# A change to a kernel

A Trainium2 kernel in raw Bass. Each change is traced through the code before it is run; then its result is given, and at the end why.

## The inputs

From the reference program:

~~~python
D_MODEL = 1024
BATCH = 1
SEQ = 2048
DEPTH = 1
CHUNK = 64
Q_BLOCK = 128
EPS = 1e-6
MLA_HEADS = 8
MLA_NOPE = 64
MLA_ROPE = 32
MLA_V = 64
MLA_QK = MLA_NOPE + MLA_ROPE
Q_LORA = 768
KV_LORA = 256
ROPE_THETA = 10000.0
MLA_WIDTH = MLA_HEADS * MLA_V
HG_HEADS = 8
HG_DK = 64
HG_DV = 64
HG_KEY_WIDTH = HG_HEADS * HG_DK
HG_WIDTH = HG_HEADS * HG_DV
HG_BLOCK = 32
N_BRANCH = 2
IN_SPLITS = (Q_LORA, KV_LORA, MLA_ROPE, MLA_WIDTH,
             HG_KEY_WIDTH, HG_KEY_WIDTH, HG_WIDTH, HG_WIDTH,
             N_BRANCH * D_MODEL)
D_IN = sum(IN_SPLITS)
kernel_name = "hybrid_mla_hgrn2_gated_merge"
_drawn_inputs = setup_inputs
def setup_inputs(seed: int = 0) -> dict:
    key = jax.random.key(seed)
    ks = jax.random.split(key, 14)
    def nrm(k, shape, fan_in):
        return jax.random.normal(k, shape, jnp.float32) * (fan_in ** -0.5)
    def gain(k, shape):
        return 1.0 + 0.02 * jax.random.normal(k, shape, jnp.float32)
    return {
        "x": jax.random.normal(ks[0], (BATCH, SEQ, D_MODEL), jnp.float32),
        "g_pre": gain(ks[1], (DEPTH, D_MODEL)),
        "w_in": nrm(ks[2], (DEPTH, D_MODEL, D_IN), D_MODEL),
        "b_gate": 0.01 * jax.random.normal(ks[3], (DEPTH, N_BRANCH * D_MODEL), jnp.float32),
        "g_q": gain(ks[4], (DEPTH, Q_LORA)),
        "w_uq": nrm(ks[5], (DEPTH, Q_LORA, MLA_HEADS * MLA_QK), Q_LORA),
        "g_kv": gain(ks[6], (DEPTH, KV_LORA)),
        "w_ukv": nrm(ks[7], (DEPTH, KV_LORA, MLA_HEADS * (MLA_NOPE + MLA_V)), KV_LORA),
        "lb_logits": 0.1 * jax.random.normal(ks[8], (DEPTH + 1, HG_KEY_WIDTH), jnp.float32),
        "g_hgrn": gain(ks[9], (DEPTH, HG_DV)),
        "w_branch_a": nrm(ks[10], (DEPTH, MLA_WIDTH, D_MODEL), MLA_WIDTH),
        "w_branch_b": nrm(ks[11], (DEPTH, HG_WIDTH, D_MODEL), HG_WIDTH),
        "w_out": nrm(ks[12], (DEPTH, D_MODEL, D_MODEL), D_MODEL),
        "g_post": gain(ks[13], (DEPTH, D_MODEL)),
    }
def setup_inputs(seed=0):
    import zlib
    import numpy as np
    out = dict(_drawn_inputs(seed))
    spreads = {}
    factors = {'b_gate': 8.0, 'g_q': 8.0, 'g_kv': 8.0, 'g_hgrn': 3.768, 'g_post': 3.88}
    for name, (base, spread) in spreads.items():
        noise = np.random.default_rng([zlib.crc32(name.encode()), seed]).standard_normal(out[name].shape)
        drawn = base * np.exp(spread * noise) if base else spread * noise
        out[name] = __import__('jax').numpy.asarray(drawn.astype(out[name].dtype))
    for name, factor in factors.items():
        out[name] = (out[name] * factor).astype(out[name].dtype)
    return out
~~~

## The kernel

This version passes the check below. Parts that the changes do not touch are left out, as marked.

~~~python
import numpy as np
import concourse.bass as bass
from concourse import mybir
from contextlib import ExitStack
from collections import namedtuple
F32 = mybir.dt.float32
F32R = mybir.dt.float32r
ALU = mybir.AluOpType
ACT = mybir.ActivationFunctionType
AX = mybir.AxisListType
ds = bass.ds
P = 128
S = 2048
D = 1024
KD = D // P
TT = S // P
BLK = 512
NB = S // BLK
TPB = BLK // P
EPS = 1e-6
HEADS = 8
NOPE, ROPE, VD = 64, 32, 64
QK = NOPE + ROPE
Q_LORA, KV_LORA = 768, 256
KQ, KKV = Q_LORA // P, KV_LORA // P
# ... lines 26 to 29 left out
HG_BLOCK = 64
HG_MID = HG_BLOCK // 2
PAIRS = HEADS // 2
NCH = S // HG_BLOCK
W = HEADS * VD
# ... lines 35 to 43 left out
N_LORA = KQ + KKV
# ... lines 45 to 48 left out
N_FM = T_ML + 2 * KD
# ... lines 50 to 65 left out
KH = KD // 2
FW, TW = P, W // 2
# ... lines 68 to 79 left out
def input_projection(nc, plain_hi, plain_lo, sums_hi, sums_lo, shared, early, x, g_pre, w_in, b_gate, lb_logits, g_hgrn, ident_d, causal_d,
                     projT, gateTok, hgTok, rsRow, rsTok):
    SEQ = projection_units()
# ... lines 83 to 118 left out
    with ExitStack() as ctx:
        def sb(name, shape, dt=F32):
            return ctx.enter_context(nc.sbuf_tensor(name, shape, dt))
        def sem(name):
            sems.append(nc.alloc_semaphore(name))
            return sems[-1]
        with nc.sbuf_tensor("t_raw", [P, KD, W], F32) as t_raw, nc.sbuf_tensor("t_hi", [P, 2, KH, TW], F32R) as t_hi, \
                nc.sbuf_tensor("t_lo", [P, 2, KH, TW], F32R) as t_lo:
            pass
        with nc.sbuf_tensor("c_room", [P, 14, BLK], F32), nc.sbuf_tensor("c_sum_hi", [P, BLK], F32R) as c_sum_hi, \
                nc.sbuf_tensor("c_sum_lo", [P, BLK], F32R) as c_sum_lo:
            pass
        x_tile = sb("x_tile", [P, 2, TPB, D])
        with nc.sbuf_tensor("t_first", [P, 2, TPB * TW], F32) as t_first:
            pass
        with nc.sbuf_tensor("c_squares", [P, 2, 2, BLK], F32) as c_squares:
# ... lines 135 to 137 left out
        with nc.sbuf_tensor("t_second", [P, 2, TPB * TW], F32) as t_second:
            pass
        outs = sb("outs", [P, 4, BLK])
        gain = sb("gain", [P, KD])
# ... lines 142 to 159 left out
        ident = shared.ident
# ... lines 161 to 180 left out
        w_hi_ready = sem("w_hi_ready")
        w_ready = sem("w_ready")
        prod_done = sem("prod_done")
# ... lines 184 to 192 left out
        next_in = sem("next_in")
# ... lines 194 to 225 left out
        def slot_free(u, i):
# ... lines 227 to 237 left out
            of = {("F", "P"): (4, 5, 6, 3), ("F", "F"): (4, 5, 6, 3), ("T", "T"): (4, 5, 6, 3), ("T", "F"): (3, 3, 6, 6),
# ... lines 239 to 318 left out
        with nc.Block() as block:
            @block.sync
            def _(sp):
# ... lines 322 to 347 left out
                def load_next_constants():
                    sp.dma_start(shared.causal[:], causal_d).then_inc(next_const, 16)
                    sp.dma_start(shared.bias, b_gate.rearrange("o (k p) -> p (o k)", p=P),
                                 allow_slow_non_contiguous=True).then_inc(next_const, 16)
                    for row in range(2):
                        sp.dma_start(shared.lb_in[:, row], lb_logits[row:row + 1].rearrange("o (h p) -> p (o h)", p=P),
                                     allow_slow_non_contiguous=True).then_inc(next_const, 16)
                    sp.dma_start(shared.gain[:], g_hgrn[0:1, :].to_broadcast([P, VD])).then_inc(next_const, 16)
                def place(u, half, second):
                    p, of, n = SEQ[u]
# ... lines 358 to 368 left out
                for j in range(TPB):
                    load_x(0, j)
                    if j == 1:
                        sp.dma_start(ident[:], ident_d).then_inc(const_in, 16)
                        sp.dma_start(gain[:], g_pre.rearrange("o (k p) -> p (o k)", p=P),
                                     allow_slow_non_contiguous=True).then_inc(const_in, 16)
# ... lines 375 to 432 left out
            def _(pool):
# ... lines 434 to 437 left out
                def first_sums(u):
                    (b11, b12), (b21, b22) = raw_blocks(u)
                    n, room = 4 * sums_before(u), sum_room(u)
# ... lines 441 to 708 left out
            def _(dve):
# ... lines 710 to 732 left out
                def lo_of_operand(m):
                    u = UNIT_OF[m]
                    dve.wait_ge(w_hi_ready, m + 1)
                    if kind(u) == "R":
                        dve.tensor_tensor(rope_w[:, :, ROPE:2 * ROPE], rope_raw[:], rope_w[:, :, 0:ROPE].bitcast(F32), ALU.subtract)\
                           .then_inc(w_ready, 1)
# ... lines 739 to 742 left out
                    dve.tensor_tensor(slot_lo(u, i), operand(u, i), slot_hi(u, i).bitcast(F32), ALU.subtract).then_inc(w_ready, 1)
# ... lines 744 to 761 left out
                def combine(m):
# ... lines 763 to 767 left out
                    if kind(u) == "P":
                        if i in (1, 3):
                            dve.wait_ge(prod_done, m + 1)
# ... lines 771 to 784 left out
                    if i in (U2_AT, U3_AT, C22_AT, C21_AT, C12_AT):
                        dve.wait_ge(prod_done, m + 1)
# ... lines 787 to 872 left out
                dve.wait_ge(next_in, 80)
            @block.tensor
            def _(pe):
# ... lines 876 to 914 left out
                def plain_product(u, i):
                    p, half, second = SEQ[u][0], i // 2, i % 2
                    pe.wait_ge(w_ready, OB[u] + 2 * second + 2)
# ... lines 918 to 925 left out
                    last.then_inc(prod_done, 1)
                def product(u, i):
                    pe.wait_ge(w_ready, OB[u] + i + 1)
# ... lines 929 to 949 left out
                    last.then_inc(prod_done, 1)
# ... lines 951 to 961 left out
                def rope_products(u):
                    p = SEQ[u][0]
                    pe.wait_ge(w_ready, OB[u] + 1)
# ... lines 965 to 970 left out
                    last.then_inc(prod_done, 1)
# ... lines 972 to 994 left out
                pe.transpose(bank[0:2 * TT, 6, 0:P], c_rstd[:], ident[:]).then_inc(c_row_turned, 1)
    clear_semaphores(nc, sems)
class Shared:
    def __init__(self, nc, ctx):
        def sb(name, shape, dt=F32):
            return ctx.enter_context(nc.sbuf_tensor("shared_" + name, shape, dt))
# ... lines 1001 to 1003 left out
        self.ident = sb("ident", [P, P])
        self.causal = sb("causal", [P, P], mybir.dt.int32)
        self.gain = sb("gain", [P, VD])
        small = sb("small", [P, P // 2])
        self.bias = small[:, 0:2 * KD]
        self.lb_in = small[:, 16:16 + 2 * PAIRS].rearrange("p (r h) -> p r h", r=2)
        self.lb_tmp = small[:, 24:24 + 3 * PAIRS].rearrange("p (r h) -> p r h", r=3)
# ... lines 1011 to 1016 stand in the diff
        self.ket = self.w_hi[:, 0].rearrange("p (u k) n -> p u (k n)", u=2)
class Early:
    def __init__(self, nc, ctx):
        def sb(name, shape, dt=F32):
            return ctx.enter_context(nc.sbuf_tensor("early_" + name, shape, dt))
# ... lines 1022 to 1034 left out
class Recurrence:
    def __init__(self, nc, ctx):
        CPB = BLK // HG_BLOCK
        def sb(name, shape, dt=F32):
            return ctx.enter_context(nc.sbuf_tensor("d_" + name, shape, dt))
# ... lines 1040 to 1052 left out
        self.o_sum = sb("o_sum", [P, 2, TPB, VD])
        self.inside = sb("inside", [P, BLK], mybir.dt.bfloat16)
        self.v_raw = sb("v_raw", [P, TPB, 2 * VD])
        self.v = sb("v", [P, TPB, 2, 2 * VD], F32R)
        self.mean = sb("mean", [P, 2 * TPB])
# ... lines 1058 to 1063 stand in the diff
class Small:
    def __init__(self, nc, ctx):
        def sb(name, shape, dt=F32):
            return ctx.enter_context(nc.sbuf_tensor("small_" + name, shape, dt))
        self.ident = sb("ident", [P, P])
        self.fold = sb("fold", [P, VD])
        self.early_q = sb("early_q", [P, P], F32R)
        self.late_k = sb("late_k", [P, P], F32R)
        self.mask_raw = sb("mask_raw", [P, 2, P])
        self.chunk_min = sb("chunk_min", [P, 2, NB])
        self.least = sb("least", [P, 2])
# ... lines 1075 to 1081 stand in the diff
    CPT = P // HG_BLOCK
    FIRST_PLACES = 8, 11, 11, 14, 15, (16, 16)
    PLACES = 0, 1, 1, 8, 9, (11, 12)
    HALVES = (slice(0, 64), slice(64, P))
    sems = []
    with ExitStack() as ctx:
        def sem(name):
            sems.append(nc.alloc_semaphore("d_" + name))
            return sems[-1]
        w_raw = [early.w_raw, shared.w_raw[:, 1]]
        w_hi = [early.w_hi, shared.w_hi[:, 1]]
        w_lo = [early.w_lo, shared.w_lo[:, 1]]
        q_in2, f_in2 = early.q_in, early.f_in
        v_raw = [early.v_raw, own.v_raw[:]]
        v = [early.v, own.v]
        ket = shared.ket
# ... lines 1098 to 1103 left out
        ident, causal, bias, gain, lb, span = shared.ident, shared.causal, shared.bias, shared.gain, shared.lb, shared.span
# ... lines 1105 to 1114 left out
        prod_done = sem("prod_done")
# ... lines 1116 to 1161 left out
        next_in = sem("next_in")
# ... lines 1163 to 1169 left out
        with nc.Block() as block:
            @block.sync
            def _(sp):
# ... lines 1173 to 1204 left out
                for arrived in qf_in:
                    sp.sem_inc(arrived, 32)
                for blk in range(NB):
                    unit(0, blk, blk)
# ... lines 1209 to 1214 stand in the diff
                sp.wait_ge(w_split, UNITS)
                sp.dma_start(shared.kv_weights, w_ukv.rearrange("(k p) n -> p k n", p=P)).then_inc(next_in, 16)
# ... lines 1217 to 1223 stand in the diff
                pool.memset(eps[:], EPS).then_inc(const_set, 1)
                pool.memset(masked[:], 0.0).then_inc(const_set, 1)
                pool.memset(decay[:], 0.0).then_inc(const_set, 1)
                pool.memset(states[:], 0.0).then_inc(const_set, 1)
# ... lines 1228 to 1251 left out
            def _(act):
                def logits(n, j):
                    act.wait_ge(prod_done, n * NJ + (j + 1))
# ... lines 1255 to 1262 left out
                def log_f(pair, n, u, trips):
# ... lines 1264 to 1268 left out
                    act.activation(e[:], f_in2[:, u], ACT.Ln, scale=span[:, ds(pair, 1)], bias=lb[:, ds(pair, 1)]).then_inc(ln_ready, 1)
# ... lines 1270 to 1272 left out
                def factors(n):
# ... lines 1274 to 1278 left out
                    act.activation(e[:], cum[:], ACT.Exp, scale=-1.0).then_inc(down_ready, 1)
                def round_unit(n, u):
# ... lines 1281 to 1283 left out
                    act.activation(ki[:, 0], e[:], ACT.Copy).then_inc(ki_hi, 1)
# ... lines 1285 to 1287 left out
                    act.activation(qd[:, 0], q_in2[:, u], ACT.Copy).then_inc(qd_hi, 1)
                def round_weights(n, u):
                    act.wait_ge(w_arrived[u], n * 8 + (16 - 8 * u))
                    if not is_first(n - 1):
                        act.wait_ge(prod_done, n * NJ - NJ)
                    act.activation(w_hi[u], w_raw[u], ACT.Copy).then_inc(w_hi_done, 1)
                def inverse_rms(n):
                    act.wait_ge(mean_ready, n + 1)
                    act.activation(logm[:], mean[:], ACT.Ln, bias=eps[:, 0:1], scale=1.0 / VD).then_inc(log_ready, 1)
                    act.wait_ge(log_ready, n + 1)
                    act.activation(rms[:], logm[:], ACT.Exp, scale=-0.5).then_inc(rms_ready, 1)
                def unit(pair, blk, n, more):
                    u = blk % 2
                    act.wait_ge(ket_turned, n + 1)
                    act.activation(ket[:, 0], bank[:, B_TURN[0]], ACT.Copy).then_inc(ket_hi, 1)
# ... lines 1303 to 1305 left out
                    for hh in range(2):
                        act.wait_ge(masked_ready, n * 2 + (hh + 1))
                        act.activation(a_hl[:, hh, 0], masked[:, hh], ACT.Copy).then_inc(a_hi, 1)
                    act.wait_ge(carried, n + 1)
                    for c in range(CPT):
                        act.wait_ge(updated, n * CPT + (c + 1))
                        act.activation(chunk_c(HALVES[1], c),
                                       bank[HALVES[1], B_UPD + c].rearrange("p (t h v) -> p t h v", h=2, v=VD)[:, :, 1],
                                       ACT.Copy).then_inc(upd_act, 1)
# ... lines 1315 to 1318 left out
                    act.activation(s_hl[:, :, 0], states[:, :, 1:CPB + 1].rearrange("p v c -> p c v"), ACT.Copy).then_inc(s_hi, 1)
# ... lines 1320 to 1322 left out
                    for hh in range(2):
                        act.wait_ge(o_done, n * 2 + (hh + 1))
                        act.activation(o_fm[:, hh], bank[:, B_SCORE + hh], ACT.Copy).then_inc(o_fm_ready, 1)
# ... lines 1326 to 1347 left out
            def _(dve):
# ... lines 1349 to 1377 left out
                def scaled_by_gain(n):
                    dve.wait_ge(normed, n + 1)
                    dve.wait_ge(o_stored, n * 16 + 16)
                    dve.tensor_tensor(o_out[:].rearrange("p t h n -> p h t n"), o_sum[:],
                                      gain[:].unsqueeze(1).unsqueeze(1).to_broadcast([P, 2, TPB, VD]), ALU.mult).then_inc(o_ready, 1)
# ... lines 1383 to 1439 left out
                dve.tensor_scalar(gain[:], gain[:], -1.0, None, ALU.mult).then_inc(inside_set, 1)
# ... lines 1441 to 1455 left out
            def _(pe):
# ... lines 1457 to 1493 left out
                def from_states(n):
                    pe.wait_ge(s_lo, n + 1)
                    for c in range(CPB):
                        own = slice(c * HG_BLOCK, (c + 1) * HG_BLOCK)
# ... lines 1498 to 1527 left out
                def unit(n, u, places):
                    for g in range(NJ * KD):
# ... lines 1530 to 1535 left out
                        last = three_products(pe, bank[:, j], (w_hi[u][:, k], w_lo[u][:, k]),
                                              (hT_hi[:, j, k], hT_lo[:, j, k]), k == 0, k == KD - 1)
                        if k == KD - 1:
                            last.then_inc(prod_done, 1)
# ... lines 1540 to 1545 left out
    kept = [o_stored] + stored
    clear_semaphores(nc, [x for x in sems if x not in kept])
    def outputs_stored(engine):
        engine.wait_ge(o_stored, 16 + 16 * UNITS)
        for x in stored:
# ... lines 1551 to 1557 stand in the diff
    E_LAST = E_END - Q_EV
    ROWS_BESIDE = {(1, NB - 1, i): rows for i, rows in enumerate(((0, 1), (2, 3), (4, 5), (6,), (7,), (8,)))}
    RING, OUTS, TURNED = 6, 4, 5
# ... lines 1561 to 1567 stand in the diff
    TILES = (tuple(range(KQ, N_LORA)), tuple(range(KQ)))
    N_WKV, N_WQ = 2 * KKV, 3 * KQ
    sems = []
    with ExitStack() as ctx:
        def sb(name, shape, dt=F32):
            return ctx.enter_context(nc.sbuf_tensor("b_" + name, shape, dt))
# ... lines 1574 to 1580 stand in the diff
        wk_lo = sb("wk_lo", [P, KKV, W], F32R)
        wv_hi = sb("wv_hi", [P, KKV, W], F32R)
        wv_lo = sb("wv_lo", [P, KKV, W], F32R)
        out = sb("out", [P, OUTS, 2, BLK], F32R)
        turned = sb("turned", [P, TURNED, BLK])
# ... lines 1586 to 1588 left out
        c_hi, c_lo = [], []
        for u in range(2):
            c_hi.append(sb(f"c_hi{u}", [P, N_LORA, BLK], F32R))
            c_lo.append(sb(f"c_lo{u}", [P, N_LORA, BLK], F32R))
        wq_hi = sb("wq_hi", [P, KQ, X_END], F32R)
        wq_lo = sb("wq_lo", [P, KQ, X_END], F32R)
        k_x = sb("k_x", [NB * HALF_ROPE, 2, BLK])
        k_cs = sb("k_cs", [NB * HALF_ROPE, 2, BLK])
        k_t = sb("k_t", [NB * HALF_ROPE, 2, BLK])
# ... lines 1598 to 1609 stand in the diff
        cs_in = sem("cs_in")
        k_in = sem("k_in")
        c_hi_ready = sem("c_hi_ready")
        c_ready = [sem("ckv_ready"), sem("cq_ready")]
        cs_ready = sem("cs_ready")
        prod_done = sem("prod_done")
# ... lines 1616 to 1629 left out
        def products_of(g, blk):
            return number(g, blk, EVICTIONS[g] - 1) + 1
        def bank_of(e):
            return e % RING if e < E_LAST else (0, 1, 6, 7)[(e - E_LAST) % 4]
        def turn_use(g, blk, i):
            return TURN_USES.index((g, blk, i))
# ... lines 1636 to 1672 stand in the diff
        PREPARED = [(KV, 0, 0), (KV, 0, 1)] + [job[1:] for e in NUMBERS for job in BESIDE.get(e, ()) if job[0] == "c"]
        PREPARED_AT = {c: n for n, c in enumerate(PREPARED)}
        def banks_read(pe):
            pe.wait_ge(const_in, 32)
            pe.wait_ge(turned_ready, turn_use(Q, NB - 1, Q_EV - 1) + 1)
        def sync(sp, attend):
            def load_c(blk, g):
                first, end = TILES[g][0], TILES[g][-1] + 1
                sp.dma_start(c_lo[blk % 2][:, first:end].bitcast(F32),
                             projT[first:end, :, block_cols(blk)].rearrange("k p n -> p k n")).then_inc(c_in[blk % 2][g], 16)
                load_rs(blk, g)
            def load_rs(blk, g):
                sp.dma_start(rs[:, g, blk % 2], rsRow[g:g + 1, block_cols(blk)].to_broadcast([P, BLK])).then_inc(rs_in[blk % 2][g], 16)
            def load_c_again(blk, g):
                sp.wait_ge(prod_done, products_of(g, blk - 2))
# ... lines 1688 to 1690 left out
            def store(g, blk, i):
                e, cols = number(g, blk, i), block_cols(blk)
                if g == KV and i >= V_AT:
# ... lines 1694 to 1696 left out
                for part in range(2):
                    src = out[:, e % OUTS, part].bitcast(F32)
                    if g == KV and i < V_AT:
                        dma = sp.dma_start(knT[i, part, :, cols], src)
                    elif g == KV:
                        dma = sp.dma_start(vTok[blk * TPB + i - V_AT, :, part * BLK:(part + 1) * BLK], src)
                    elif i < X_AT:
                        dma = sp.dma_start(qnT[i, part, :, cols], src)
                    else:
                        dma = sp.dma_start(qpT[part, i - X_AT, :, cols], src)
                    dma.then_inc(stored[e % OUTS], 16)
            def stored_up_to(n):
# ... lines 1709 to 1727 stand in the diff
                    store(g, blk, i)
                    if (g, blk, i) == (Q, 3, 0):
                        sp.wait_ge(w_ready, len(W_PARTS))
                        sp.wait_ge(prod_done, products_of(KV, NB - 1))
# ... lines 1732 to 1734 left out
        def gpsimd(pool, attend):
            def load_cs(blk):
                for part, row in ((0, NOPE), (1, QK + HALF_ROPE)):
                    for h in range(HEADS):
                        pool.dma_start(cos_sin[h * HALF_ROPE:(h + 1) * HALF_ROPE, part],
                                     rope_d[row:row + HALF_ROPE, block_cols(blk)]).then_inc(cs_in, 16)
            def load_k():
                for blk in range(NB):
                    to, cols = slice(blk * HALF_ROPE, (blk + 1) * HALF_ROPE), block_cols(blk)
                    for part, row in ((0, NOPE), (1, QK + HALF_ROPE)):
                        for low in range(2):
                            rows = slice(low * ROPE + part * HALF_ROPE, low * ROPE + (part + 1) * HALF_ROPE)
                            pool.dma_start((k_x, k_t)[low][to, part], projT[T_PE, rows, cols]).then_inc(k_in, 16)
                        pool.dma_start(k_cs[to, part], rope_d[row:row + HALF_ROPE, cols]).then_inc(k_in, 16)
            def store_k(y):
                pool.wait_ge(k_lo, y + 1)
                for blk in range(NB):
                    for part in range(2):
                        pool.dma_start(kpT[part, y * HALF_ROPE:(y + 1) * HALF_ROPE, block_cols(blk)],
                                     k_out[blk * HALF_ROPE:(blk + 1) * HALF_ROPE, part].bitcast(F32)).then_inc(k_stored, 16)
            def stored_up_to(n):
# ... lines 1756 to 1762 stand in the diff
            load_cs(1)
            store_k(1)
            pool.wait_ge(cs_ready, 4)
            load_cs(2)
            pool.wait_ge(w_ready, len(W_PARTS))
            pool.wait_ge(prod_done, products_of(KV, NB - 1))
# ... lines 1769 to 1772 left out
            for of in range(2):
                attend.load_first_queries(pool, of)
            pool.wait_ge(cs_ready, 6)
            load_cs(3)
            for of in range(2, NB):
                stored_up_to(number(Q, of, 0) + Q_EV)
                attend.load_first_queries(pool, of)
# ... lines 1780 to 1791 stand in the diff
            def evict(g, blk, i):
                e = number(g, blk, i)
                if e >= OUTS:
                    act.wait_ge(stored[e % OUTS], e // OUTS * 32)
                if g == KV and i >= V_AT:
                    t = blk * TPB + i - V_AT
                    act.wait_ge(const_in, 32)
                    act.wait_ge(prod_done, e + 1)
                    act.activation(out[:, e % OUTS].rearrange("p a (h c n) -> p (a h) c n", c=2, n=VD)[:, :, 0],
                                   per_head(bank[:, bank_of(e)], VD), ACT.Copy, scale=rstd[:, t:t + 1]).then_inc(v_hi, 1)
                else:
                    use = turn_use(g, blk, i)
                    act.wait_ge(turned_ready, use + 1)
                    act.activation(out[:, e % OUTS, 0], turned[:, use % TURNED], ACT.Copy).then_inc(out_hi, 1)
            def round_shared_key(y):
# ... lines 1807 to 1809 left out
                act.activation(k_out[:, 0], k_t[:, 0], ACT.Copy).then_inc(k_hi, 1)
            for m in range(KKV):
                round_weights(m)
                prepare(KV, 0, m)
            for m in range(KKV, N_WKV):
                round_weights(m)
            for g, blk in BLOCKS:
                for i in range(EVICTIONS[g]):
                    evict(g, blk, i)
                    for job in BESIDE.get((g, blk, i), ()):
# ... lines 1820 to 1827 stand in the diff
                    if (g, blk, i) in KEY_TURNS:
# ... lines 1829 to 1837 stand in the diff
                dve.wait_ge(c_hi_ready, n + 1)
                dve.tensor_tensor(c_lo[u][:, tile], raw_latents(g, blk, m), c_hi[u][:, tile].bitcast(F32), ALU.subtract)\
                   .then_inc(c_ready[g], 1)
            def scaled_table(blk):
                dve.wait_ge(cs_in, 16 * 2 * HEADS * (blk + 1))
# ... lines 1843 to 1848 left out
            def scale(g, blk, i):
                e, use = number(g, blk, i), turn_use(g, blk, i)
                dve.wait_ge(prod_done, e + 1)
# ... lines 1852 to 1865 left out
            def rotate(blk):
# ... lines 1867 to 1871 left out
                dve.wait_ge(prod_done, e1 + 1)
# ... lines 1873 to 1875 left out
                dve.wait_ge(prod_done, e2 + 1)
# ... lines 1877 to 1901 left out
            for g, blk in BLOCKS:
                for i in range(EVICTIONS[g]):
# ... lines 1904 to 1921 left out
                    for job in BESIDE.get((g, blk, i), ()):
                        if job[0] == "c":
                            prepare(*job[1:])
                        else:
                            split_weights(N_WKV + job[1])
                    for y, (of, at, _) in enumerate(KEY_TURNS):
                        if (g, blk) == (of, at) and i in (0, 2):
                            (turn_shared_key, split_shared_key)[i // 2](y)
        def tensor(pe, attend):
            def bank_read(e):
                g, blk, i = NUMBERS[e]
                if g == KV and i >= V_AT:
                    pe.wait_ge(v_lo, blk * TPB + i - V_AT + 1)
                elif i < X_AT:
                    pe.wait_ge(turned_ready, turn_use(g, blk, i) + 1)
                else:
                    pe.wait_ge(cross_ready, blk * 4 + 2 * (i - X_AT + 1))
            for g, blk in BLOCKS:
# ... lines 1940 to 1948 stand in the diff
                    if users:
                        bank_read(users[-1])
                    dst, depth = bank[:, bank_of(e)], len(TILES[g])
# ... lines 1952 to 1957 stand in the diff
                        if g == KV and i < V_AT:
                            a, b = (wk_hi[:, k, of], wk_lo[:, k, of]), (c_hi[u][:, tile], c_lo[u][:, tile])
                        elif g == KV:
                            a, b = (c_hi[u][:, tile, of], c_lo[u][:, tile, of]), (wv_hi[:, k], wv_lo[:, k])
                        else:
                            a, b = (wq_hi[:, k, of], wq_lo[:, k, of]), (c_hi[u][:, tile], c_lo[u][:, tile])
                        last = three_products(pe, dst, a, b, k == 0, k == depth - 1)
                    last.then_inc(prod_done, 1)
                    if (g, blk, i) == (Q, NB - 1, 0):
                        pe.wait_ge(turned_ready, turn_use(Q, NB - 2, X_AT - 1) + 1)
# ... lines 1968 to 1989 left out
def attention(nc, small, latent, qnT, qpT, knT, kpT, vTok, ident_d, oA):
# ... lines 1991 to 1994 left out
    TILE_AT, TILES = {}, 0
# ... lines 1996 to 2028 left out
    with ExitStack() as ctx:
        def sb(name, shape, dt=F32):
            return ctx.enter_context(nc.sbuf_tensor(name, shape, dt))
        def sem(name):
            sems.append(nc.alloc_semaphore("c_" + name))
            return sems[-1]
# ... lines 2035 to 2044 left out
        ident, fold, early_q, late_k, mask_raw = small.ident, small.fold, small.early_q, small.late_k, small.mask_raw
# ... lines 2046 to 2074 left out
        def load_first_keys(sp):
            for half in range(2):
                sp.dma_start(fold[half * VD:(half + 1) * VD, :], ident_d[0:VD, 0:VD]).then_inc(const_in, 16)
            for part in range(2):
                sp.dma_start(k_sb[0][0:NOPE, part].bitcast(F32), knT[0, part, 0:NOPE]).then_inc(first_k, 16)
        def load_first_values(sp):
            sp.dma_start(v_sb[0][:].bitcast(F32), vTok[:, :, 0:P].rearrange("t p n -> p t n")).then_inc(first_v, 16)
        def load_first_shared_key(sp):
            for part in range(2):
                sp.dma_start(k_sb[0][PE_ROWS, part].bitcast(F32), kpT[part]).then_inc(first_k, 16)
        def load_first_queries(sp, blk):
            cols = slice(blk * BLK, (blk + 1) * BLK)
            for part in range(2):
                sp.dma_start(q_sb[0][0:NOPE, part, cols].bitcast(F32), qnT[0, part, 0:NOPE, cols]).then_inc(first_q[blk], 16)
                for y in range(2):
                    sp.dma_start(q_sb[0][NOPE + y * (ROPE // 2):NOPE + (y + 1) * (ROPE // 2), part, cols].bitcast(F32),
                                 qpT[part, y, 0:ROPE // 2, cols]).then_inc(first_q[blk], 16)
# ... lines 2092 to 2148 left out
        def scores_done(engine):
            engine.wait_ge(qk_done, HEADS * CHUNKS)
        def scores_read(engine):
            engine.wait_ge(exp_done, HEADS * PIECES + 1)
        def tiles_read(engine):
            engine.wait_ge(pv_done, HEADS * TILES + 1 + RING)
        def banks_read(engine):
            engine.wait_ge(turn_read, HEADS * TURNS + 1)
            engine.wait_ge(o_copied, HEADS * NB + 1)
# ... lines 2158 to 2172 left out
        def sync(sp, output):
            for part in range(2):
                sp.dma_start(k_sb[1][PE_ROWS, part].bitcast(F32), kpT[part]).then_inc(head_in[1], 16)
            def load_head(i, u):
                for part in range(2):
# ... lines 2178 to 2180 left out
                    for y in range(2):
                        sp.dma_start(q_sb[u][NOPE + y * (ROPE // 2):NOPE + (y + 1) * (ROPE // 2), part].bitcast(F32),
                                     qpT[part, y, ds(i * ROPE + u * (ROPE // 2), ROPE // 2), :]).then_inc(head_in[u], 16)
# ... lines 2184 to 2186 left out
                sp.dma_start(v_sb[u][:].bitcast(F32),
                             vTok[:, :, ds(i * (2 * P) + u * P, P)].rearrange("t p n -> p t n")).then_inc(head_in[u], 16)
# ... lines 2189 to 2216 left out
        def scalar(act, output):
            def hi_part(h, tile):
# ... lines 2219 to 2222 left out
                act.wait_ge(pv_done, h * TILES + (at + 2))
                act.activation(pT[:, at % RING, 0, r0 * P:], turn[TURN_AT[tile] % TURN_RING][:, r0 * P:], ACT.Copy)\
                   .then_inc(hi_ready, 1)
            act.wait_ge(latent.k_stored, 16 * 4 * NB)
# ... lines 2227 to 2368 left out
def merge_and_output(nc, small, attend, x, oA, oB, gateTok, projT, w_branch_a, w_branch_b, w_out, g_post, result):
    sems = []
    with ExitStack() as ctx:
        def sb(name, shape, dt=F32):
            return ctx.enter_context(nc.sbuf_tensor("e_" + name, shape, dt))
        def sem(name):
            sems.append(nc.alloc_semaphore("e_" + name))
            return sems[-1]
# ... lines 2377 to 2379 left out
        with nc.sbuf_tensor("e_second_branch", [P, TPB, 2, BLK], F32) as second_branch:
# ... lines 2381 to 2384 left out
        with nc.sbuf_tensor("e_first_branch", [P, TPB, 2, BLK], F32) as first_branch:
# ... lines 2386 to 2393 left out
        gain = sb("gain", [P, D])
# ... lines 2395 to 2402 left out
        ident = small.ident
# ... lines 2404 to 2439 left out
        Q = 2 * TPB
# ... lines 2441 to 2481 left out
        def round_weights(act, blk, m):
# ... lines 2483 to 2485 left out
            act.activation(wb_hi[:, m % 2], wb_raw[:, m % 2], ACT.Copy).then_inc(wb_rounded, 1)
# ... lines 2487 to 2492 left out
        def round_uT(act, blk, p, br):
            for k in range(KW):
# ... lines 2495 to 2497 left out
                act.activation(uT[:, br, k, 0], bank[:, B_TURN + k], ACT.Copy).then_inc(uT_hi, 1)
# ... lines 2499 to 2529 left out
        def sync(sp):
# ... lines 2531 to 2542 left out
            sp.dma_start(gain[:], g_post[0:1, :].to_broadcast([P, D])).then_inc(const_in, 16)
# ... lines 2544 to 2597 left out
        def scalar(act):
# ... lines 2599 to 2603 left out
            def block_work(blk, more, first=False):
                for m in range(KD):
# ... lines 2606 to 2612 left out
                    act.activation(mT[m][:, 0], part_a[:], ACT.Copy).then_inc(m_hi, 1)
                    if more and m < EARLY:
                        sigmoid_of_gate(blk + 1, m)
                    if first:
                        act.wait_ge(wo_in[m % 2], 16 * (m // 2 + 1))
                        act.activation(wo_hi[:, m], y[:, m % 2], ACT.Copy).then_inc(wo_rounded, 1)
                for t in range(TPB):
# ... lines 2620 to 2627 left out
                    act.activation(std[:], ss[:, 0:1], ACT.Sqrt, bias=eps[:, 0:1], scale=1.0 / D).then_inc(std_ready, 1)
# ... lines 2629 to 2637 left out
        def vector(dve):
# ... lines 2639 to 2653 left out
            def block_work(blk, more, first=False):
# ... lines 2655 to 2672 left out
                for t in range(TPB):
# ... lines 2674 to 2678 left out
                    dve.scalar_tensor_tensor(y[:, t % 2], bank[:, PAIR_AT[slot]:PAIR_AT[slot] + 2].rearrange("p b n -> p (b n)"), rstd[:, 0:1],
                                             gain[:], ALU.mult, ALU.mult).then_inc(y_scaled, 1)
# ... lines 2681 to 2728 left out
def hybrid_mla_hgrn2_gated_merge(nc, x, g_pre, w_in, b_gate, g_q, w_uq, g_kv, w_ukv, lb_logits, g_hgrn,
# ... lines 2730 to 2732 left out
    projT = scratch("projT", N_FM, P, S)
    gateTok = scratch("gateTok", 2, TT, P, W)
    hgTok = scratch("hgTok", TT, P, W)
    qnT = scratch("qnT", PAIRS, 2, P, S)
    qpT = scratch("qpT", 2, 2, P, S)
    knT = scratch("knT", PAIRS, 2, P, S)
    kpT = scratch("kpT", 2, ROPE, S)
    vTok = scratch("vTok", TT, P, HEADS * P)
    rsRow = scratch("rsRow", 2, S)
    rsTok = scratch("rsTok", P, TT)
    oA = scratch("oA", TT, P, W)
    oB = scratch("oB", TT, P, W)
    with ExitStack() as ctx:
        plain_hi = ctx.enter_context(nc.sbuf_tensor("plain_hi", [P, 2, KD, BLK], F32R))
        plain_lo = ctx.enter_context(nc.sbuf_tensor("plain_lo", [P, 2, KD, BLK], F32R))
        with ExitStack() as room:
            own = Recurrence(nc, room)
        sums_hi = ctx.enter_context(nc.sbuf_tensor("sums_hi", [P, 4, KD // 2, BLK], F32R))
        sums_lo = ctx.enter_context(nc.sbuf_tensor("sums_lo", [P, 4, KD // 2, BLK], F32R))
# ... lines 2752 to 2766 stand in the diff
    with nc.Block() as block:
        @block.sync
        def _(sp):
            output.first_counts(sp, None, None)
            outputs_stored(sp)
            latent.sync(sp, attend)
# ... lines 2773 to 2775 left out
        def _(pool):
            attend.masks(pool)
            latent.gpsimd(pool, attend)
# ... lines 2779 to 2799 left out
    clear_semaphores(nc, recurrence_sems + latent_sems + attend_sems + output_sems)
# ... lines 2801 to 2814 left out
    data = {name: inputs[name] for name in _INS}
    data = {name: a.reshape(a.shape[-2:]) for name, a in data.items()}
# ... lines 2817 to 2827 left out
~~~

## The check

Each version is built for the chip and then run in the instruction-level simulator with its race detector on. The run must end, and the outputs must be finite and agree with the reference within bounds. A version can fail by a data race, a semaphore race, a deadlock, NaN or inf, wrong values, a read of memory that it has not written, or a refusal by the build. The simulator fills memory that was never written with NaN and refuses most reads of bytes that still belong to an earlier tile. The race detector takes semaphore waits and drains, with what follows from them, as order. Queue order serves between TensorE's matmuls and transposes, except in the row-tile case below; on another engine it does not order a compute instruction's write after an earlier compute instruction's read, whatever the distance. It also counts as data races, when nothing orders them, two engines on one PSUM bank and 32-partition quadrant, reads included; two matmuls from different row tiles of one tiling mode into one bank and quadrant; and two Pool instructions in which different Q7 cores both read or both write the same 16 partitions, the cores being counted from each operand's start partition. A wait on an engine's compute instruction covers its earlier compute instructions. Most reads of SBUF or PSUM bytes last written under another tensor's name are refused, padding included.

## Change 1, to the kernel above

~~~diff
--- before.py
+++ after.py
@@ -1011,6 +1011,7 @@
         self.lb = small[:, 36:36 + PAIRS]
         self.span = small[:, 40:40 + PAIRS]
         self.kv_gain = small[:, 44:44 + KKV]
+        self.q_gain = small[:, 46:46 + KQ]
         self.kv_weights = self.w_raw[:].rearrange("p u k n -> p u (k n)")
         self.v_raw0 = sb("v_raw0", [P, D])
         self.kv_latents = self.v_raw0[:].rearrange("p (t n) -> p t n", n=BLK)
@@ -1058,6 +1059,16 @@
         self.logm = sb("logm", [P, 2 * TPB])
         self.rms = sb("rms", [P, 2 * TPB])
         self.eps = sb("eps", [P, 1])
+        sb("pad", [P, 727])
+        self.wq_rest = sb("wq_rest", [P, KQ - 2, HEADS * QK])
+    def beside_early(self, nc, ctx):
+        def sb(name, shape, dt=F32):
+            return ctx.enter_context(nc.sbuf_tensor("d_" + name, shape, dt))
+        sb("pad0", [P, 896])
+        self.wq_two = sb("wq_two", [P, 2, HEADS * QK])
+        sb("pad1", [P, P * TPB])
+        self.next_latents = sb("next_latents", [P, KKV, BLK])
+        self.stored_from(nc, ctx)
     def stored_from(self, nc, ctx):
         self.stage = ctx.enter_context(nc.sbuf_tensor("d_stage", [P, 2, BLK], F32))
         self.o_out = ctx.enter_context(nc.sbuf_tensor("d_o_out", [P, TPB, 2, VD], F32))
@@ -1075,7 +1086,7 @@
         self.sums = sb("sums", [P, NB, TPB, 2])
         self.total = sb("total", [P, TPB])
         self.inv = sb("inv", [P, TPB])
-def merge_logits_and_recurrence(nc, hT_hi, hT_lo, shared, early, own, w_in, projT, hgTok, oB, w_ukv, g_kv):
+def merge_logits_and_recurrence(nc, hT_hi, hT_lo, shared, early, own, w_in, projT, hgTok, oB, w_ukv, g_kv, w_uq, g_q):
     UNITS = PAIRS * NB
     NJ = 2
     CPB = BLK // HG_BLOCK
@@ -1209,6 +1220,11 @@
                 with sp.Fori(1, PAIRS - 1) as pair:
                     for blk in range(NB):
                         unit(pair, blk, pair * NB + blk)
+                w_uq_v = w_uq.rearrange("(k p) n -> p k n", p=P)
+                sp.dma_start(own.wq_rest[:], w_uq_v[:, 2:]).then_inc(next_in, 16)
+                sp.dma_start(own.wq_two[:], w_uq_v[:, 0:2]).then_inc(next_in, 16)
+                sp.dma_start(own.next_latents[:], projT[KQ:N_LORA, :, BLK:2 * BLK].rearrange("k p n -> p k n")).then_inc(next_in, 16)
+                sp.dma_start(shared.q_gain, g_q.rearrange("o (k p) -> p (o k)", p=P), allow_slow_non_contiguous=True).then_inc(next_in, 16)
                 for blk in range(NB - 1):
                     unit(PAIRS - 1, blk, (PAIRS - 1) * NB + blk, True)
                 sp.dma_start(shared.kv_gain, g_kv.rearrange("o (k p) -> p (o k)", p=P), allow_slow_non_contiguous=True).then_inc(next_in, 16)
@@ -1217,7 +1233,7 @@
                 sp.dma_start(shared.kv_latents, projT[KQ:N_LORA, :, 0:BLK].rearrange("k p n -> p k n")).then_inc(next_in, 16)
                 store_o(NB - 2, UNITS - 2)
                 store_o(NB - 1, UNITS - 1)
-                sp.wait_ge(next_in, 48)
+                sp.wait_ge(next_in, 112)
             @block.gpsimd
             def _(pool):
                 pool.sem_inc(v_split, 1)
@@ -1551,7 +1567,7 @@
             engine.wait_ge(x, 16 + 16 * UNITS)
     return kept, outputs_stored
 PE_ROWS, ROT_ROWS = slice(NOPE, QK), slice(QK, P)
-def latent_projections(nc, small, shared, projT, rsRow, rsTok, g_q, w_uq, rope_d, ident_d, qnT, qpT, knT, kpT, vTok):
+def latent_projections(nc, small, shared, own, projT, rsRow, rsTok, rope_d, ident_d, qnT, qpT, knT, kpT, vTok):
     V_AT, KV_EV = PAIRS, PAIRS + TPB
     X_AT, Q_EV = PAIRS, PAIRS + 2
     E_END = NB * (KV_EV + Q_EV)
@@ -1561,7 +1577,7 @@
     HALF_ROPE = ROPE // 2
     X1, X2, X_END = W, W + P, W + 2 * P
     KV, Q = 0, 1
-    BLOCKS = ((KV, 0), (KV, 1), (Q, 0), (KV, 2), (Q, 1), (KV, 3), (Q, 2), (Q, 3))
+    BLOCKS = ((KV, 0), (Q, 0), (KV, 1), (KV, 2), (Q, 1), (KV, 3), (Q, 2), (Q, 3))
     EVICTIONS, TURNS = (KV_EV, Q_EV), (PAIRS, Q_EV)
     NUMBERS = [(g, blk, i) for g, blk in BLOCKS for i in range(EVICTIONS[g])]
     TURN_USES = [(g, blk, i) for g, blk in BLOCKS for i in range(TURNS[g])]
@@ -1574,7 +1590,7 @@
         def sem(name):
             sems.append(nc.alloc_semaphore("b_" + name))
             return sems[-1]
-        wq_raw = sb("wq_raw", [P, KQ, HEADS * QK])
+        sb("room", [P, KQ, HEADS * QK])
         wkv_raw = shared.kv_weights
         sb("spare", [P, KKV, HEADS * P])
         wk_hi = sb("wk_hi", [P, KKV, W], F32R)
@@ -1598,12 +1614,10 @@
         k_out = sb("k_out", [NB * HALF_ROPE, 2, BLK], F32R)
         rs = sb("rs", [P, 2, 2, BLK])
         ident = small.ident
-        gain = sb("gain", [P, N_LORA])
         rstd = sb("rstd", [P, TT])
         bank = ctx.enter_context(nc.psum_tensor("bankB", [P, 8, BLK], F32))
         const_in = sem("const_in")
         rs_in = [[sem(f"rs_in{u}_{g}") for g in range(2)] for u in range(2)]
-        wq_in = sem("wq_in")
         w_hi_ready = sem("w_hi_ready")
         w_ready = sem("w_ready")
         c_in = [[sem(f"c_in{u}_{g}") for g in range(2)] for u in range(2)]
@@ -1636,37 +1650,48 @@
         def block_cols(blk):
             return slice(blk * BLK, (blk + 1) * BLK)
         wkv_v = wkv_raw.rearrange("p k (h n) -> p k h n", n=P)
-        wq_v = wq_raw[:].rearrange("p k (h n) -> p k h n", n=QK)
         def per_head(ap, n):
             return ap.rearrange("p (h n) -> p h n", n=n)
+        def raw_query_weights(k):
+            raw = own.wq_two[:, k] if k < 2 else own.wq_rest[:, k - 2]
+            return raw.rearrange("p (h n) -> p h n", n=QK)
         def gain_of(k):
-            return gain[:, k:k + 1] if k < KQ else shared.kv_gain[:, k - KQ:k - KQ + 1]
+            return shared.q_gain[:, k:k + 1] if k < KQ else shared.kv_gain[:, k - KQ:k - KQ + 1]
         def raw_latents(g, blk, m):
-            return shared.kv_latents[:, m] if (g, blk) == (KV, 0) else c_lo[blk % 2][:, TILES[g][m]].bitcast(F32)
-        KV_PARTS = [(hi[:, k], lo[:, k], wkv_v[:, k, :, n0:n0 + NOPE], NOPE, KQ + k)
+            if g == KV and blk < 2:
+                return (shared.kv_latents, own.next_latents)[blk][:, m]
+            return c_lo[blk % 2][:, TILES[g][m]].bitcast(F32)
+        KV_PARTS = [(per_head(hi[:, k], NOPE), per_head(lo[:, k], NOPE), wkv_v[:, k, :, n0:n0 + NOPE], KQ + k)
                     for hi, lo, n0 in ((wk_hi, wk_lo, 0), (wv_hi, wv_lo, NOPE)) for k in range(KKV)]
-        Q_PARTS = [(wq_hi[:, k, to:to + HEADS * n], wq_lo[:, k, to:to + HEADS * n], wq_v[:, k, :, of:of + n], n, k)
-                   for k in range(KQ) for to, of, n in ((0, 0, NOPE), (X1, NOPE, HALF_ROPE), (X2, NOPE + HALF_ROPE, HALF_ROPE))]
-        W_PARTS = KV_PARTS + Q_PARTS
+        Q_PARTS = [(per_head(wq_hi[:, k, 0:W], NOPE), per_head(wq_lo[:, k, 0:W], NOPE), raw_query_weights(k)[:, :, 0:NOPE], k)
+                   for k in range(KQ)]
+        X_PARTS = [(per_head(wq_hi[:, k, to:to + P], HALF_ROPE), per_head(wq_lo[:, k, to:to + P], HALF_ROPE),
+                    raw_query_weights(k)[:, :, of:of + HALF_ROPE], k)
+                   for k in range(KQ) for to, of in ((X1, NOPE), (X2, NOPE + HALF_ROPE))]
+        W_PARTS = KV_PARTS + Q_PARTS + X_PARTS
         KEY_TURNS = ((KV, 2, 0), (Q, 1, 0))
         BESIDE = {}
         def beside(g, blk, i, *jobs):
             BESIDE[g, blk, i] = jobs
+        beside(KV, 0, 0, ("w", 0), ("w", 1))
+        for i in range(4):
+            beside(KV, 0, 1 + i, ("w", 2 + i), ("c", Q, 0, i))
+        beside(KV, 0, 5, ("c", Q, 0, 4), ("c", Q, 0, 5))
+        beside(KV, 0, 6, ("w", 6), ("w", 7), ("w", 8))
+        beside(KV, 0, 7, ("w", 9), ("w", 10), ("w", 11))
+        beside(Q, 0, 0, ("w", 12), ("w", 13), ("w", 14))
+        beside(Q, 0, 1, ("w", 15), ("w", 16), ("w", 17))
+        beside(Q, 0, 2, ("c", KV, 1, 0), ("c", KV, 1, 1))
         for i in range(2):
-            beside(KV, 0, i, ("c", KV, 1, i))
-        for i in range(6):
-            beside(KV, 0, 2 + i, ("w", 2 * i), ("w", 2 * i + 1))
+            beside(Q, 0, 3 + i, ("c", KV, 2, i))
         for i in range(3):
-            beside(KV, 1, i, ("w", 12 + 2 * i), ("w", 13 + 2 * i))
-        for i in range(4):
-            beside(KV, 1, 3 + i, ("c", Q, 0, i))
-        beside(KV, 1, 7, ("c", Q, 0, 4), ("c", Q, 0, 5))
-        for blk in (0, 1):
-            for i in range(2):
-                beside(Q, blk, 1 + i, ("c", KV, blk + 2, i))
-            for i in range(3):
-                beside(Q, blk, 3 + i, ("c", Q, blk + 1, i))
-                beside(KV, blk + 2, i, ("c", Q, blk + 1, 3 + i))
+            beside(KV, 1, 1 + i, ("c", Q, 1, i))
+            beside(KV, 2, i, ("c", Q, 1, 3 + i))
+        for i in range(2):
+            beside(Q, 1, 1 + i, ("c", KV, 3, i))
+        for i in range(3):
+            beside(Q, 1, 3 + i, ("c", Q, 2, i))
+            beside(KV, 3, i, ("c", Q, 2, 3 + i))
         beside(Q, 2, 1, ("c", Q, 3, 0), ("c", Q, 3, 1))
         for i in range(4):
             beside(Q, 2, 2 + i, ("c", Q, 3, 2 + i))
@@ -1709,19 +1734,16 @@
                 for slot, s in enumerate(stored):
                     sp.wait_ge(s, 32 * ((n - slot + OUTS - 1) // OUTS))
             load_rs(0, KV)
-            sp.dma_start(gain[:, 0:KQ], g_q.rearrange("o (k p) -> p (o k)", p=P),
-                         allow_slow_non_contiguous=True).then_inc(wq_in, 16)
+            load_c(0, Q)
             sp.dma_start(rstd[:], rsTok).then_inc(const_in, 16)
             sp.dma_start(ident[:], ident_d).then_inc(const_in, 16)
-            load_c(1, KV)
-            sp.dma_start(wq_raw[:], w_uq.rearrange("(k p) n -> p k n", p=P)).then_inc(wq_in, 16)
-            load_c(0, Q)
+            load_rs(1, KV)
             for g, blk in BLOCKS:
                 for i in range(EVICTIONS[g]):
-                    if (g, blk, i) == (KV, 1, KV_EV - 2):
+                    if (g, blk, i) == (Q, 0, 0):
                         load_c_again(2, KV)
-                    if (g, blk, i) == (Q, 0, 1):
                         load_c(1, Q)
+                    if (g, blk, i) == (KV, 2, 1):
                         load_c_again(3, KV)
                     if g == Q and blk in (1, 2) and i == 0:
                         load_c_again(blk + 1, Q)
@@ -1756,7 +1778,7 @@
                 for slot, s in enumerate(stored):
                     pool.wait_ge(s, 32 * ((n - slot + OUTS - 1) // OUTS))
             load_cs(0)
-            pool.wait_ge(prod_done, products_of(KV, 1))
+            pool.wait_ge(w_ready, len(W_PARTS))
             load_k()
             store_k(0)
             pool.wait_ge(cs_ready, 2)
@@ -1780,12 +1802,14 @@
             pool.wait_ge(turned_ready, len(TURN_USES))
         def scalar(act, attend):
             def round_weights(m):
-                hi, lo, raw, n, k = W_PARTS[m]
-                act.activation(per_head(hi, n), raw, ACT.Copy, scale=gain_of(k)).then_inc(w_hi_ready, 1)
+                hi, lo, raw, k = W_PARTS[m]
+                act.activation(hi, raw, ACT.Copy, scale=gain_of(k)).then_inc(w_hi_ready, 1)
             def prepare(g, blk, m):
                 tile, u = TILES[g][m], blk % 2
-                if (g, blk) != (KV, 0):
-                    act.wait_ge(c_in[u][g], blk // 2 * 16 + (0 if (g, u) == (KV, 0) else 16))
+                if g == Q or blk >= 2:
+                    act.wait_ge(c_in[u][g], blk // 2 * 16 + (0 if g == KV else 16))
+                if (g, blk) == (Q, 1):
+                    act.wait_ge(w_ready, len(W_PARTS))
                 if blk >= 2:
                     act.wait_ge(prod_done, products_of(g, blk - 2))
                 act.activation(c_hi[u][:, tile], raw_latents(g, blk, m), ACT.Copy).then_inc(c_hi_ready, 1)
@@ -1820,8 +1844,6 @@
                         if job[0] == "c":
                             prepare(*job[1:])
                         else:
-                            if job[1] == 0:
-                                act.wait_ge(wq_in, 32)
                             round_weights(N_WKV + job[1])
                     for row in ROWS_BESIDE.get((g, blk, i), ()):
                         attend.first_exponentials(act, row)
@@ -1829,9 +1851,9 @@
                         round_shared_key(KEY_TURNS.index((g, blk, i)))
         def vector(dve, attend):
             def split_weights(m):
-                hi, lo, raw, n, k = W_PARTS[m]
+                hi, lo, raw, k = W_PARTS[m]
                 dve.wait_ge(w_hi_ready, m + 1)
-                dve.scalar_tensor_tensor(per_head(lo, n), raw, gain_of(k), per_head(hi, n).bitcast(F32),
+                dve.scalar_tensor_tensor(lo, raw, gain_of(k), hi.bitcast(F32),
                                          ALU.mult, ALU.subtract).then_inc(w_ready, 1)
             def prepare(g, blk, m):
                 tile, n, u = TILES[g][m], PREPARED_AT[g, blk, m], blk % 2
@@ -1940,9 +1962,8 @@
                 u = blk % 2
                 for i in range(EVICTIONS[g]):
                     e = number(g, blk, i)
-                    if i == 0:
-                        if (g, blk) == (Q, 0):
-                            pe.wait_ge(w_ready, N_WKV + N_WQ)
+                    if (g, blk, i) == (Q, 0, X_AT):
+                        pe.wait_ge(w_ready, N_WKV + N_WQ)
                     if (g, blk, i) == (KV, 0, V_AT):
                         pe.wait_ge(w_ready, N_WKV)
                     users = [x for x in range(e) if bank_of(x) == bank_of(e)]
@@ -1952,6 +1973,8 @@
                     for k, tile in enumerate(TILES[g]):
                         if (g, blk, i) == (KV, 0, 0):
                             pe.wait_ge(w_ready, k + 1)
+                        if (g, blk, i) == (Q, 0, 0):
+                            pe.wait_ge(w_ready, N_WKV + k + 1)
                         if i == 0:
                             pe.wait_ge(c_ready[g], blk * len(TILES[g]) + k + 1)
                         of = slice(i % V_AT * P, (i % V_AT + 1) * P) if g == KV else slice(i * P, (i + 1) * P)
@@ -2752,15 +2775,14 @@
         shared = Shared(nc, ctx)
         with ExitStack() as room:
             early = Early(nc, room)
-            room.enter_context(nc.sbuf_tensor("early_pad", [P, 3968], F32))
-            own.stored_from(nc, room)
+            own.beside_early(nc, room)
         input_projection(nc, plain_hi, plain_lo, sums_hi, sums_lo, shared, early, x, g_pre, w_in, b_gate, lb_logits, g_hgrn, ident, causal,
                          projT, gateTok, hgTok, rsRow, rsTok)
         recurrence_sems, outputs_stored = merge_logits_and_recurrence(nc, plain_hi, plain_lo, shared, early, own, w_in, projT, hgTok,
-                                                                      oB, w_ukv, g_kv)
+                                                                      oB, w_ukv, g_kv, w_uq, g_q)
     with ExitStack() as ctx:
         small = Small(nc, ctx)
-        latent_sems, latent = latent_projections(nc, small, shared, projT, rsRow, rsTok, g_q, w_uq, rope, ident, qnT, qpT, knT, kpT, vTok)
+        latent_sems, latent = latent_projections(nc, small, shared, own, projT, rsRow, rsTok, rope, ident, qnT, qpT, knT, kpT, vTok)
         attend_sems, attend = attention(nc, small, latent, qnT, qpT, knT, kpT, vTok, ident, oA)
         output_sems, output = merge_and_output(nc, small, attend, x, oA, oB, gateTok, projT, w_branch_a, w_branch_b, w_out, g_post,
                                                result)
~~~

### Trace

1. Hunks in order.
- `Shared`: adds `q_gain = small[:, 46:46 + KQ]`, columns 46 to 51 of a 64-column tensor.
- `Recurrence`: adds `pad` and `wq_rest` (4 x 768 floats, 12288 B) plus `beside_early` (pad0 3584 B, `wq_two` 6144, pad1 2048, `next_latents` 4096).
- Recurrence sync: four more DMAs on `next_in`; the wait goes 48 to 112.
- `latent_projections`: `wq_raw` becomes `room`; `gain` and `wq_in` go; `BLOCKS` and `BESIDE` are reordered; weight parts split into KV, Q and X; `load_c(1, KV)` is dropped.
- sync/gpsimd/scalar/vector/tensor: waits follow the new order. Top level: `early_pad` becomes `beside_early`.

2. Counts on `next_in`. Four new DMAs and three old ones (kv_gain, kv_weights, kv_latents) give 7 x 16 = 112. Matches.

3. Does `beside_early` move stage and o_out? 3584 + 6144 + 2048 + 4096 = 15872 = 3968 x 4. They stay where they were.

4. `BESIDE` weights: w0, w1 after (KV,0,0); w2 to w5 after i = 1..4; w6..w11 at i = 6, 7; w12..w17 at (Q,0,0) and (Q,0,1). That is 18 = 6 Q parts + 12 X parts, so `W_PARTS` has 4 + 18 = 22. The c jobs cover Q0 (4 + 2), KV1, KV2, KV3, and Q1 to Q3 with six each. `PREPARED` is complete.

5. PE waits. (Q,0,0) waits `N_WKV + k + 1`, up to 10, satisfied by w0..w5, which ACT rounds before Q starts. (Q,0,X_AT), i = 4, waits 22; the last job is beside (Q,0,1). No cycle shows.

6. `c_in`. KV block 1 now reads `next_latents` and needs no count. `load_c_again(2, KV)` is the first increment of `c_in[0][KV]`; `prepare` waits 1 x 16 + 0 = 16. Block 3 likewise waits 16 on `c_in[1][KV]`. Q keeps 16 and 32. The counts close.

7. The loads now rest on addresses surviving between phases, so the layout is needed. The contexts nest as stacks and the left-over names are read inside `latent_projections`, whose own tensors start again from the bottom. First phase: `plain_hi`, `plain_lo` 32768 B each and `sums_hi`, `sums_lo` 32768 each, so `Shared` begins at 131072. Its three weight tensors (lines 1001 to 1003, left out) must be 8192 B each: `kv_weights` is a [P, 2, 1024] view of `w_raw`, and `ket` gives two 512 rows out of `w_hi[:, 0]`. Then ident 155648, causal 156160, gain 156672, `small` 156928, `v_raw0` 157184 to 161280. `q_gain` is at 156928 + 184 = 157112 to 157136.

8. Second phase: Small takes 512 + 256 + 512 + 512 + 1024 + 32 + 8 + 128 + 16 + 16 = 3016 B (3072 if padded to 32). Taking 3072: room to 21504, spare to 29696, wk/wv to 46080, `out` to 62464, `turned` to 72704. Lines 1586 to 1588 are left out; call them x bytes. Four c tensors of 16384 end at 138240 + x. `wq_hi` is 138240 + x to 156672 + x, `wq_lo` to 175104 + x. The rest (k_x, k_cs, k_t, k_out, rs, rstd) ends at 199744 + x, and the Trainium skill gives about 208 KiB usable, so x is at most about 13,100.

9. What does x look like? With x = 12288, the Q tiles of `c_hi[1]` run from 117760 to 130048, exactly 12288 B, the size of `wq_rest`, which fits the new `if (g, blk) == (Q, 1): act.wait_ge(w_ready, len(W_PARTS))`. k_cs would start at 191488 and k_out at 199680, 8192 B apart, which equals `wq_two` plus pad1; this fits `pool.wait_ge(w_ready, len(W_PARTS))` before `load_k()`. So the raw weights and next latents look protected.

10. Is `q_gain` protected too? At x = 12288, `wq_hi` is 150528 to 168960 and tile k = 2 is 156672 to 159744. `q_gain` lies at offset 440 B, elements 110 to 115 of tile 2, inside `wq_hi[:, k, 0:W]`. For any other x from 0 to about 13,100 the address 157112 still falls in `wq_hi` or `wq_lo`, since their span always contains it. The 56 B of padding doubt does not alter this.

11. Earlier, was that harmless? `shared.kv_gain` beside it is read only by the four KV parts, before any `wq_hi` write, and the query gains sat in their own `gain` tensor, now removed. Now `gain_of(k)` returns `shared.q_gain[:, k:k + 1]` for k below 6, read in all 18 Q and X parts.

12. Run by hand. m = 8 and 9 (k = 0, 1) write tiles 0 and 1, below `small`. m = 10 is w2, after evict (KV,0,1): ACT executes `act.activation(hi, raw, ACT.Copy, scale=gain_of(k))` with hi over tile 2 columns 0 to 511. It writes over the whole of `q_gain`. DVE then waits `w_hi_ready` >= 11 and executes `dve.scalar_tensor_tensor(lo, raw, gain_of(k), hi.bitcast(F32), ...)` with k = 2. Its scalar operand holds elements of `b_wq_hi`, written under another name. ACT's next part, m = 11, reads `q_gain` column 3 from the same overwritten bytes. No wait can help: the semaphore itself makes the DVE read follow the overwrite.

13. Could a race be met first? ACT's write at m = 10 follows DVE's reads of columns 0 and 1 in splits 8 and 9. `round_weights` waits on nothing; evict (KV,0,1) waits `turned_ready`, and whether DVE's scale there follows those splits depends on lines 1904 to 1921, left out. So a race is possible, the stale-name read certain.

14. Remaining place: `load_c(1, Q)` at (Q,0,0) writes `c_lo[1]` from 134144, over `kv_weights`. It comes after `load_c_again(2, KV)`, which waits `products_of(KV, 0)`, and PE had waited `N_WKV` by V_AT. Closed.

15. Weighing: counts, barriers and raw-weight placement hold. The query gains are put in a region that the rounded query weights overwrite while the gains are still being read. The refused read in DVE's split of part 10 is expected on every schedule; a data race on the same bytes is the second possibility, wrong values the third. The left-out sizes are the main uncertainty.

Verdict before the run: it reads memory that it has not written, or goes out of bounds (chance of passing: 12 in 100).

### Result

The version read memory that it had not written, or went out of bounds.

~~~text
RuntimeError: Attempt to read data for sbuf tensor shared_small (id: 39) accessed memory that's potentially conflicting with
  - b_wq_hi (line 1589, 
~~~

## Trying a fix

Step 12 found this: the message's `shared_small` is the tensor behind `q_gain`, and `b_wq_hi` is the writer over it; the rest is cut. The gains need bytes untouched until the last split. `pad1`, beside `wq_two`, likely lies where the first writer is `load_k()`, behind `w_ready`.

~~~diff
--- before.py
+++ after.py
@@ -1012,5 +1012,4 @@
         self.span = small[:, 40:40 + PAIRS]
         self.kv_gain = small[:, 44:44 + KKV]
-        self.q_gain = small[:, 46:46 + KQ]
         self.kv_weights = self.w_raw[:].rearrange("p u k n -> p u (k n)")
         self.v_raw0 = sb("v_raw0", [P, D])
@@ -1067,5 +1066,5 @@
         sb("pad0", [P, 896])
         self.wq_two = sb("wq_two", [P, 2, HEADS * QK])
-        sb("pad1", [P, P * TPB])
+        self.q_gain = sb("pad1", [P, P * TPB])[:, 0:KQ]
         self.next_latents = sb("next_latents", [P, KKV, BLK])
         self.stored_from(nc, ctx)
@@ -1225,5 +1224,5 @@
                 sp.dma_start(own.wq_two[:], w_uq_v[:, 0:2]).then_inc(next_in, 16)
                 sp.dma_start(own.next_latents[:], projT[KQ:N_LORA, :, BLK:2 * BLK].rearrange("k p n -> p k n")).then_inc(next_in, 16)
-                sp.dma_start(shared.q_gain, g_q.rearrange("o (k p) -> p (o k)", p=P), allow_slow_non_contiguous=True).then_inc(next_in, 16)
+                sp.dma_start(own.q_gain, g_q.rearrange("o (k p) -> p (o k)", p=P), allow_slow_non_contiguous=True).then_inc(next_in, 16)
                 for blk in range(NB - 1):
                     unit(PAIRS - 1, blk, (PAIRS - 1) * NB + blk, True)
@@ -1657,5 +1656,5 @@
             return raw.rearrange("p (h n) -> p h n", n=QK)
         def gain_of(k):
-            return shared.q_gain[:, k:k + 1] if k < KQ else shared.kv_gain[:, k - KQ:k - KQ + 1]
+            return own.q_gain[:, k:k + 1] if k < KQ else shared.kv_gain[:, k - KQ:k - KQ + 1]
         def raw_latents(g, blk, m):
             if g == KV and blk < 2:
~~~

The view adds no bytes and moves no tensor, and `next_in` still reaches 112. All gain reads precede `w_ready` at 22, which `load_k()` awaits before it writes the `k_` inputs there. `kv_gain` may stay, since its readers finish before part 10. The risks are the left-out sizes behind the address of `pad1`, and a later race that the refused read hid; both look smaller than the chance of a pass. Chance of passing: 80 in 100.

The patched version passed the check.

The run confirms that `pad1` holds the gains safely through all 18 query parts; the patched version was not run on a chip. That `load_k()` is the first writer there was a guess at left-out sizes. "before part 10" should read before part 6, since w2 is m = 6. The patch cures the fault and gives up nothing of the change. The latent phase's own `gain`, with its DMA and wait, would serve too.

## Why change 1 failed

The rule is the check's: most reads of SBUF or PSUM bytes last written under another tensor's name are refused, padding included. Before the change the query gains stood in the latent phase's own `gain` tensor, and `shared.kv_gain` served only the four KV parts, whose reads come before the `wq_hi` write over those bytes; for the DVE reads this rests on the passing run, since lines 1904 to 1921 are left out.

If the gain columns themselves are overwritten, as the computed addresses show, a chip would scale by rounded weights and give wrong values (not run).

The trace in hindsight. The forecast was right, and steps 10 to 12 decided it. Step 12 misnumbers the parts: `round_weights(N_WKV + job[1])` with `N_WKV` = 4 makes w0 and w1 (k = 0, 1) m = 4 and 5, w2 (k = 2) m = 6 and the next part m = 7. So "m = 8 and 9 (k = 0, 1)", "m = 10 is w2", "`w_hi_ready` >= 11" and "m = 11" are false, step 13 repeats the slip in "m = 10" and "splits 8 and 9", and step 15 in "DVE's split of part 10", which is part 6. The tiles and gain columns named there are unchanged by this. Step 13 rightly leaves the race open, since lines 1904 to 1921 are left out. Steps 7 to 9 rest on left-out shapes and a guessed x; the failing run settles that the two tensors overlap, not which column was read first.

To carry over. When a change parks a constant in a tensor of an earlier phase, lay its byte range over the later phase's tensors and check that its last read comes before the first write there, above all when the reading instruction is itself that writer.
